# A change to a kernel

A Trainium2 kernel in Tile. Each change is traced through the code before it is run; then its result is given, and at the end why.

## The inputs

From the reference program:

~~~python
D_MODEL = 1024
BATCH = 1
SEQ = 256
DEPTH = 1
MIX_WIDTH = D_MODEL
MLA_WIDTH = MIX_WIDTH // 2
RET_WIDTH = MIX_WIDTH - MLA_WIDTH
MLA_HEADS = 4
MLA_NOPE_DIM = 128
MLA_ROPE_DIM = 64
MLA_QK_DIM = MLA_NOPE_DIM + MLA_ROPE_DIM
MLA_V_DIM = MLA_WIDTH // MLA_HEADS
MLA_Q_RANK = 256
MLA_KV_RANK = 128
Q_BLOCK = 128
RET_HEADS = 4
RET_HEAD_DIM = RET_WIDTH // RET_HEADS
RET_CHUNK = 128
MEM_TOKENS = 256
CROSS_HEADS = 4
CROSS_HEAD_DIM = D_MODEL // CROSS_HEADS
N_GROUPS = 4
EXPERTS_PER_GROUP = 8
N_EXPERTS = N_GROUPS * EXPERTS_PER_GROUP
TOP_K = 2
EXPERT_FF = 256
ROPE_BASE = 10000.0
EPS = 1e-6
NEG_INF = -1e30
IN_SPLITS = (MLA_Q_RANK, MLA_KV_RANK, MLA_ROPE_DIM, RET_WIDTH, RET_WIDTH, RET_WIDTH, RET_WIDTH)
IN_COLS = sum(IN_SPLITS)
DEPTH_2 = 2
HEAD_DIM = 64
FOX_HEADS = 8
FOX_WIDTH = FOX_HEADS * HEAD_DIM
POOL_GROUPS = 4
POOL_WINDOWS = (2, 4, 8, 16)
POOL_WIDTH = D_MODEL - FOX_WIDTH
POOL_GROUP_DIM = POOL_WIDTH // POOL_GROUPS
RWKV_HEADS = D_MODEL // HEAD_DIM
def setup_inputs(seed=0):
    out = dict(first_inputs(seed))
    for name, value in second_inputs(seed + 1).items():
        if name != "x":
            out[name + "_2"] = value
    return out
def setup_inputs(seed=0):
    import zlib
    import numpy as np
    out = dict(_drawn_inputs(seed))
    spreads = {}
    factors = {'mla_q_norm_g': 7.082,
     'mla_kv_norm_g': 8.0,
     'mla_q_qk_g': 8.0,
     'mla_k_qk_g': 8.0,
     'ret_gn_g': 13.815,
     'cross_norm_g': 8.0,
     'mem_norm_g': 4.01,
     'cross_q_qk_g': 4.271,
     'cross_k_qk_g': 4.673,
     'hy_f_bias_2': 21.808,
     'hy_q_gain_2': 118.944,
     'hy_k_gain_2': 123.4,
     'rw_k_k_2': 200.0,
     'rw_ln_b_2': 200.0,
     'moe_norm_g': 8.0,
     'router_b_group': 8.0,
     'router_b_expert': 8.0,
     'ffn_norm_2': 3.246,
     'hy_pool_scale_2': 33.063,
     'rw_w0_2': 3.654,
     'rw_w1_2': 8.0,
     'rw_w2_2': 8.0,
     'rw_a0_2': 2.776,
     'rw_a1_2': 3.354,
     'rw_a2_2': 3.321,
     'rw_k_a_2': 20.662,
     'rw_r_k_2': 2.979,
     'rw_ln_w_2': 44.842}
    for name, (base, spread) in spreads.items():
        noise = np.random.default_rng([zlib.crc32(name.encode()), seed]).standard_normal(out[name].shape)
        drawn = base * np.exp(spread * noise) if base else spread * noise
        out[name] = __import__('jax').numpy.asarray(drawn.astype(out[name].dtype))
    for name, factor in factors.items():
        out[name] = (out[name] * factor).astype(out[name].dtype)
    return out
~~~

## The kernel

This version passes the check below. Parts that the changes do not touch are left out, as marked.

~~~python
import math
from contextlib import ExitStack, contextmanager
from itertools import chain
import numpy as np
import concourse.bass as bass
import concourse.tile as tile
from concourse import mybir
F32 = mybir.dt.float32
F32R = mybir.dt.float32r
I32 = mybir.dt.int32
U32 = mybir.dt.uint32
AF = mybir.ActivationFunctionType
# ... lines 13 to 15 left out
P = 128
D = 1024
T = 256
# ... lines 19 to 103 left out
    def __init__(self, b, nk, tag, bufs, pool=None):
# ... lines 105 to 122 left out
class Norm:
    def __init__(self, b, x, gain, pool=None, tag="f"):
        self.b, self.x, self.gain = b, x, gain
        self.f = Feat(b, 8, tag, None if pool else b.nf, pool)
        self.ss = b.small.tile([P, 2, 2], F32, name=b.nm("nss"))
    def half(self, c):
        b = self.b
        for i in range(2 * c, 2 * c + 2):
# ... lines 131 to 134 left out
            for k in range(2):
                f1, f2 = self.f.k(2 * i + k)
                src = ps[:, k * T : (k + 1) * T]
                g = self.gain[:, 2 * i + k : 2 * i + k + 1]
# ... lines 139 to 157 left out
class Block:
    def __init__(self, ctx, tc, I, C, out, dbg=None, phases="ABCDEFG"):
        self.ctx, self.tc, self.nc, self.I, self.C, self.out = ctx, tc, tc.nc, I, C, out
# ... lines 161 to 163 left out
        self.wp = e(tc.tile_pool(name="wp", bufs=1))
# ... lines 165 to 171 left out
        self.held = {}
# ... lines 173 to 196 left out
            with tc.tile_pool(name="pC", bufs=1, reuse_waits="tile") as self.pp:
# ... lines 198 to 229 left out
    def t(self, shape, tag, bufs=1, dt=F32):
        pool = self.small if shape[-1] * (shape[1] if len(shape) > 2 else 1) <= 32 else self.side or self.pp
        return pool.tile(list(shape), dt, tag=tag, bufs=bufs, name=self.nm(tag))
    def s2(self, n, p=P):
        return self.pp.tile([P, 512], F32, tag="s2", bufs=self.n2, name=self.nm("s2"))[:p, :n]
    def s4(self, n, p=P):
        return self.pp.tile([P, 1024], F32, tag="s4", bufs=self.n4, name=self.nm("s4"))[:p, :n]
    def psa(self, w=512):
        return self.pa.tile([P, 512], F32, tag="acc", name=self.nm("acc"))[:, :w]
# ... lines 239 to 261 left out
    def ts(self, out, a, s1, s2=None, op0=ALU.mult, op1=None):
        if op1 is None:
            self.nc.vector.tensor_scalar(out, a, s1, None, op0)
        else:
            self.nc.vector.tensor_scalar(out, a, s1, s2, op0, op1)
# ... lines 267 to 363 left out
        at = 0
# ... lines 365 to 386 left out
    def norm_diag(self, x):
        out = []
        for t in range(2):
# ... lines 390 to 394 left out
            dg = self.t([P, P], "diag", 2)
            self.ts(dg, self.ident, r)
            out.append(dg)
# ... lines 398 to 403 left out
    def spread(self, rs):
        ps = self.psb(T)
        for t in range(2):
            dg = self.t([P, P], "diag", 2)
            self.nc.gpsimd.tensor_tensor(dg, self.ident, rs[t].broadcast_to([P, P]), ALU.mult)
            self.mm(ps[:, t * P : (t + 1) * P], self.ones, dg, True, True)
# ... lines 410 to 412 left out
    def ssq_heads(self, src, H, W):
# ... lines 414 to 418 left out
        sq = self.s2(512).rearrange("p (h w) -> p h w", h=H)
# ... lines 420 to 422 left out
    def rope_tables(self, rx):
# ... lines 424 to 430 left out
        ang = self.s2(2 * n).rearrange("p (t n) -> p t n", t=2)
        for t in range(2):
            self.ts(ang[:, t, :], inv, posf[:, t : t + 1])
        kk = self.s2(2 * n).rearrange("p (t n) -> p t n", t=2)
# ... lines 435 to 455 left out
    def rope(self, out, x, t, half, H, off):
        c = self.cos[:, t, off : off + half].unsqueeze(1).broadcast_to([P, H, half])
        s = self.sin[:, t, off : off + half].unsqueeze(1).broadcast_to([P, H, half])
        m = self.s2(H * 2 * half).rearrange("p (h w) -> p h w", h=H)
# ... lines 460 to 462 left out
        o = self.s2(H * 2 * half).rearrange("p (h w) -> p h w", h=H)
# ... lines 464 to 467 left out
    def softmax(self, ps, n, H, scale, diag=None):
        if diag is None:
            src = ps
        else:
            s = self.s2(H * n).rearrange("p (h n) -> p h n", h=H)
# ... lines 473 to 481 left out
        p = self.s2(H * n).rearrange("p (h n) -> p h n", h=H)
# ... lines 483 to 491 left out
        nc, I = self.nc, self.I
# ... lines 493 to 549 left out
    def junk(self):
        return self.s2(512).bitcast(mybir.dt.bfloat16)
    def lin_res(self, f, w, x, after=None, parts=((0, (0, 1), 0), (1, (0, 1), 1))):
# ... lines 553 to 563 left out
        nc, I = self.nc, self.I
# ... lines 565 to 669 left out
    def units(self, scores, turn, us, n, after=None):
# ... lines 671 to 714 left out
    def head_norm(self, dst, gain, c, todo, he):
        def go(t, ps):
            pv = ps.rearrange("p (h w) -> p h w", h=2)
            r = self.rstd(self.ssq_heads(pv, 2, 256), 1.0 / 256, he()[t])
            def late():
                n = self.t([P, 512], "rr", 4)
                for h in range(2):
                    self.stt(n[:, h * 256 : (h + 1) * 256], pv[:, h, :], r[:, h : h + 1], gain)
# ... lines 723 to 733 left out
        nc, I = self.nc, self.I
# ... lines 735 to 754 left out
        nc, I = self.nc, self.I
# ... lines 756 to 793 left out
    def cross_out(self, o, x, after=None):
# ... lines 795 to 813 left out
    def phase_c(self, x, o):
        nc, I = self.nc, self.I
        self.n2 = 4
        self.ring += [self.pp] * NPC
        ones = self.ones
        strict, iota = (self.pp.tile([P, n], F32, name="c_" + k) for k, n in (("strict", P), ("iota", 68)))
        wr = self.pp.tile([P, 8, 36], F32, name="wr")
        nc.gpsimd.dma_start(wr, I["router"].rearrange("(k p) c -> p k c", p=P))
        bb = self.vec_b(I["rowC"], 36, "rowC")
        for tl, k in ((strict, "strict"), (iota, "iota")):
            nc.gpsimd.dma_start(tl, self.C[k])
        gain = self.col["moe_norm_g"]
        for k in range(8):
            self.ts(wr[:, k, :], wr[:, k, :], gain[:, k : k + 1])
        xT = [self.t([P, 8, P], "xs", 2) for t in range(2)]
        ss = self.t([P, 2, 2], "ssC")
        pl = self.psb(72).rearrange("p (t e) -> p t e", t=2)
        def half(c):
            sl = slice(c * 512, c * 512 + 512)
            for t in range(2):
                ps = self.psb(512)
                for j in range(4):
                    self.tr(ps[:, j * P : (j + 1) * P], x[:, t, (4 * c + j) * P : (4 * c + j + 1) * P])
                pv = ps.rearrange("p (k c) -> p k c", k=4)
                if t:
                    nc.vector.tensor_copy(xT[t][:, 4 * c : 4 * c + 4, :], pv)
                else:
                    ins = nc.scalar.copy(xT[t][:, 4 * c : 4 * c + 4, :], pv)
                for k in range(4 * c, 4 * c + 4):
                    self.mm(pl[:, t, :], xT[t][:, k, :], wr[:, k, :], k == 0 and t == 0, k == 7)
            with self.tc.issue_after(ins.ins):
                for t in range(2):
                    self.act(self.junk()[:, :512], x[:, t, sl], AF.Square, accum_out=ss[:, t, c : c + 1])
        if o is None:
            half(0)
            half(1)
            self.ring += [self.pp] * 8
        else:
            with self.right("pS") as self.sp:
                self.cross_out(o, x, half)
                self.load_experts(NPC)
            self.po_.__exit__(None, None, None)
            p3 = self.right("pX")
            self.ring += [p3.__enter__()] * 8
        self.ring += [self.wp] * 5
        self.load_experts(31 + NPC - self.ahead)
        s2 = self.t([P, 2], "ssD")
        self.tt(s2, ss[:, :, 0], ss[:, :, 1], ALU.add)
        r = self.rstd(s2, 1.0 / D, EPS, self.small.tile([P, 2], F32, name="rC"))
        lg = self.pp.tile([P, 2, 36], F32, name="lg")
        self.tt(lg, pl, r.unsqueeze(2).broadcast_to([P, 2, 36]), ALU.mult)
        route = self.route(lg, bb, iota)
        A = next(route)
        pp = self.psb(64).rearrange("p (t e) -> p t e", t=2)
        self.mm(pp, strict, A, True, False)
        self.mm(pp[:, 1, :], ones, A[:, 0, :], False, True)
        pos = self.pp.tile([P, 2, 32], F32, name="pos")
        self.ts(pos, A, -1e6, 1e6, ALU.mult, ALU.add)
        self.tt(pos, pos, pp, ALU.add)
        def slots(g):
            m = self.t([P, 2, 4, 32], "Pm", 2)
            es = slice(4 * g, 4 * g + 4)
            for t in range(2):
                self.tt(m[:, t], pos[:, t, es].unsqueeze(2).broadcast_to([P, 4, 32]), iota[:, :32].unsqueeze(1).broadcast_to([P, 4, 32]), ALU.is_equal)
                ins = nc.vector.tensor_scalar(m[:, t], m[:, t], r[:, t : t + 1], None, ALU.mult)
            return m, ins.ins
        Pm, ins = slots(0)
        with self.tc.issue_after(ins):
            G = next(route)
            ri = self.t([P, 2], "ri", 1)
            nc.vector.reciprocal(ri, r)
            Gi = self.pp.tile([P, 2, 32], F32, name="Gi")
            self.tt(Gi, G, ri.unsqueeze(2).broadcast_to([P, 2, 32]), ALU.mult)
            over = self.pp.tile([P, 2, 32], F32, name="over")
            self.ts(over, pp, 32.0, op0=ALU.is_ge)
            self.tt(over, over, G, ALU.mult)
        acc = [self.psa(512) for _ in range(4)]
        for g in range(8):
            if g == 4:
                cnt = self.psb(32)
                with self.tc.issue_after(last.ins):
                    for t in range(2):
                        self.mm(cnt, ones, A[:, t, :], t == 0, t == 1)
                mx = self.pp.tile([P, 1], F32, name="mxc")
# ... lines 898 to 906 stand in the diff
                self.tt(PG[:, t], Pm[:, t], Gi[:, t, es].unsqueeze(2).broadcast_to([P, 4, 32]), ALU.mult)
            xs = self.t([P, 8, P], "xs", 2)
            def gather(b):
                ps = self.psb(256)
                for j in range(2):
                    k = 2 * b + j
                    for t in range(2):
                        self.mm(ps[:, j * P : (j + 1) * P], x[:, t, k * P : (k + 1) * P], Pm[:, t].rearrange("p e s -> p (e s)"), t == 0, t == 1)
                gb = gain[:, 2 * b : 2 * b + 2].unsqueeze(2).broadcast_to([P, 2, P])
                return nc.vector.tensor_tensor(xs[:, 2 * b : 2 * b + 2, :], ps.rearrange("p (k c) -> p k c", k=2), gb, ALU.mult)
            def up(k):
                w = self.expert(24 * g + 2 * k)
                for j in range(4):
                    self.mm(gu[32 * j : 32 * j + 32, :], xs[:, k, 32 * j : 32 * j + 32], w[j], k == 0, k == 7)
                self.load_experts(2)
            gather(0)
            gu = self.psb(512)
            for k in range(4):
                up(k)
                if k < 3:
                    got = gather(k + 1)
            pT = self.t([P, T], "pgT", 2)
            ps = self.psb(T)
            for t in range(2):
                self.tr(ps[:, t * P : (t + 1) * P], PG[:, t].rearrange("p e s -> p (e s)"))
# ... lines 932 to 937 stand in the diff
            hT = self.t([P, 2, P], "hT", 2)
            ps = self.psb(256)
            for k in range(2):
                self.tr(ps[:, k * P : (k + 1) * P], h[:, k * P : (k + 1) * P])
            self.act(hT, ps.rearrange("p (k c) -> p k c", k=2))
            for n in range(2):
                py = self.psb(512)
                for k in range(2):
                    w = self.expert(24 * g + 16 + 4 * n + 2 * k)
                    for j in range(4):
                        self.mm(py[32 * j : 32 * j + 32, :], hT[:, k, 32 * j : 32 * j + 32], w[j], k == 0, k == 1)
                    self.load_experts(2)
                y = self.s2(512)
                self.act(y, py)
                for t in range(2):
                    last = self.mm(acc[2 * t + n], pT[:, t * P : (t + 1) * P], y, g == 0, g == 7)
            if g < 7:
                with self.tc.issue_after(got.ins):
                    Pm, _ = slots(g + 1)
        for n in range(2):
            for t in range(2):
                sl = slice(n * 512, (n + 1) * 512)
                self.tt(x[:, t, sl], acc[2 * t + n], x[:, t, sl], ALU.add)
        if o is not None:
            p3.__exit__(None, None, None)
        return x
    def expert(self, i):
        w = [self.we.pop(i), self.we.pop(i + 1)]
        return [w[j // 2][:, j % 2, :] for j in range(4)]
    def overflow(self, x, r, gain, over, acc):
        nc = self.nc
        W = self.I["experts"].rearrange("(g n h) p c -> g n h p c", n=12, h=2)
        ov = over.rearrange("p t (g e) -> p t g e", e=4)
        hT = [self.t([P, 8, P], "xs", 2) for _ in range(2)]
        for t in range(2):
            dg = self.t([P, T], "pgT", 2)[:, :P]
            self.ts(dg, self.ident, r[:, t : t + 1])
            for b in range(2):
                ps = self.psb(512)
                for j in range(4):
                    self.mm(ps[:, j * P : (j + 1) * P], x[:, t, (4 * b + j) * P : (4 * b + j + 1) * P], dg, True, True)
                gb = gain[:, 4 * b : 4 * b + 4].unsqueeze(2).broadcast_to([P, 4, P])
                self.tt(hT[t][:, 4 * b : 4 * b + 4, :], ps.rearrange("p (k c) -> p k c", k=4), gb, ALU.mult)
        with self.tc.For_i(0, 8) as g:
            gd = bass.ds(g, 1)
            for e in range(4):
                col = self.t([P, 2], "ocol")
                for t in range(2):
                    nc.vector.tensor_copy(col[:, t : t + 1], ov[:, t, gd, e])
                h = self.s2(512).rearrange("p (b c) -> p b c", b=2)
                for b in range(2):
                    c0 = e % 2 * 512 + b * P
                    pg, pu = self.psb(T), self.psb(T)
                    for u, ps in enumerate((pg, pu)):
                        for k0 in (0, 4):
                            w = self.s2(512).rearrange("p (k f) -> p k f", k=4)
                            nc.sync.dma_start(w, W[gd, k0 : k0 + 4, e // 2, :, c0 + 256 * u : c0 + 256 * u + P].rearrange("g n p f -> p (g n) f"))
                            for t in range(2):
                                for k in range(4):
                                    self.mm(ps[:, t * P : (t + 1) * P], w[:, k, :], hT[t][:, k0 + k, :], k0 + k == 0 and t == 0, k0 + k == 7)
                    self.act(h[:, b, :], pg, AF.Silu)
                    self.tt(h[:, b, :], h[:, b, :], pu, ALU.mult)
                for n in range(2):
                    c0 = e % 2 * 512
                    ps = [self.psb(512) for _ in range(2)]
                    for b in range(2):
                        dn = self.s2(512)
                        nc.sync.dma_start(dn, W[gd, 8 + 2 * n + b, e // 2, :, c0 : c0 + 512].rearrange("g p f -> p (g f)"))
                        for t in range(2):
                            self.mm(ps[t], h[:, b, t * P : (t + 1) * P], dn, b == 0, b == 1)
                    for t in range(2):
                        y = self.s2(512)
                        self.ts(y, ps[t], col[:, t : t + 1])
                        self.mm(acc[2 * t + n], self.ident, y, False, False)
    def route(self, lg, bb, iota):
        nc = self.nc
        tl = lambda n, *s: self.pp.tile([P, *s], F32, name=n)
        red = nc.vector.tensor_reduce
        b2 = lambda ap, n: ap.unsqueeze(2).broadcast_to([P, 2, n])
        by4 = lambda ap: ap.rearrange("p t (g e) -> p t g e", g=4)
        of4 = lambda ap: ap.unsqueeze(3).broadcast_to([P, 2, 4, 8])
        def best(v, nm_):
            top, at = tl(nm_ + "m", 8), self.pp.tile([P, 8], U32, name=nm_ + "i")
            nc.vector.max(top, v)
            nc.vector.max_index(at, top, v)
            return at
        def softmax(v, n, nm_):
            mx, e, sm = tl(nm_ + "x", 2), tl(nm_ + "e", 2, n), tl(nm_ + "s", 2)
            red(mx, v, AX.X, ALU.max)
            self.tt(e, v, b2(mx, n), ALU.subtract)
            self.act(e, e, AF.Exp)
            red(sm, e, AX.X, ALU.add)
            nc.vector.reciprocal(sm, sm)
            self.tt(e, e, b2(sm, n), ALU.mult)
            return e
        gl, el = lg[:, :, :4], lg[:, :, 4:]
        gbi, eb, out, lm, sb, A, G = (tl(n, 2, w) for n, w in (("gbi", 8), ("eb", 32), ("gout", 4), ("lm", 32), ("sb", 32), ("A", 32), ("G", 32)))
        nc.vector.memset(gbi, 2 * NEG)
        both = range(2)
        self.tt(gbi[:, :, :4], gl, bb[:, :4].unsqueeze(1).broadcast_to([P, 2, 4]), ALU.add)
        self.tt(eb, el, bb[:, 4:].unsqueeze(1).broadcast_to([P, 2, 32]), ALU.add)
        gi = [best(gbi[:, t], f"g{t}") for t in both]
        for t in both:
            self.ts(out[:, t], iota[:, :4], gi[t][:, :1], NEG, ALU.not_equal, ALU.mult)
        self.tt(by4(sb), by4(eb), of4(out), ALU.add)
        ei = [best(sb[:, t], f"e{t}") for t in both]
        for t in both:
            self.ts(A[:, t], iota[:, :32], ei[t][:, :1], op0=ALU.is_equal)
        for t in both:
            last = nc.vector.scalar_tensor_tensor(A[:, t], iota[:, :32], ei[t][:, 1:2], A[:, t], ALU.is_equal, ALU.add)
        yield A
        self.tt(by4(lm), by4(el), of4(out), ALU.add)
        gp = softmax(gl, 4, "gp")
        for t in both:
            self.stt(gp[:, t], iota[:, :4], gi[t][:, :1], gp[:, t], ALU.is_equal)
        gw = tl("gw", 2)
        red(gw, gp, AX.X, ALU.add)
        p = softmax(lm, 32, "ep")
        self.tt(G, p, A, ALU.mult)
# ... lines 1057 to 1085 left out
    def phase_d(self, x, with_ffn):
        nc, I = self.nc, self.I
        I = {k[:-2]: v for k, v in I.items() if k.endswith("_2")}
# ... lines 1089 to 1122 left out
        def pools():
            for g in range(0, 4, 2):
# ... lines 1125 to 1129 left out
                pl = self.s2(512)
# ... lines 1131 to 1202 left out
        for h0 in range(0, 8, 4):
# ... lines 1204 to 1210 left out
            z = self.s2(512).rearrange("p (b c) -> p b c", b=2)
# ... lines 1212 to 1216 left out
    def phase_f(self, x, with_ffn):
        nc = self.nc
        I = {k[3:-2]: v[0] for k, v in self.I.items() if k.startswith("rw_")}
# ... lines 1220 to 1235 left out
        dg = self.norm_diag([x[:, 0, :], x[:, 1, :]])
# ... lines 1237 to 1239 left out
        for b in range(4):
            ps = self.psb(512)
            for k in range(2):
                for t in range(2):
                    self.mm(ps[:, k * T + t * P : k * T + (t + 1) * P], x[:, t, (2 * b + k) * P : (2 * b + k + 1) * P], dg[t], True, True)
# ... lines 1245 to 1258 left out
        def mix(i, f=None, blocks=range(0, 8, 2)):
            f = f or self.new_f()
            for b in blocks:
                xm = self.s2(512).rearrange("p (k c) -> p k c", k=2)
# ... lines 1263 to 1283 left out
        def low_split(ps, func, n):
            u = self.s2(T, n)
# ... lines 1286 to 1390 left out
        def k_evac(j, ps):
            sl = slice(2 * j, 2 * j + 2)
            sq, am, bo = self.s2(512), self.s2(512), self.s2(512)
# ... lines 1394 to 1400 left out
            nx = self.s2(512).rearrange("p (t h w) -> p t h w", t=2, h=4)
# ... lines 1402 to 1426 left out
        be = fmt(0)
# ... lines 1428 to 1463 left out
        for s in range(31):
            n, m = 31 - s, s + 1
            pr = self.s2(n * m).rearrange("p (a b) -> p a b", a=n)
# ... lines 1467 to 1559 left out
        held = {}
# ... lines 1561 to 1567 left out
        gb = [[self.s2(512) for _ in range(2)] for _ in range(2)]
# ... lines 1569 to 1578 left out
        for hb in range(2):
            sl = slice(hb * 512, (hb + 1) * 512)
            ln = [self.s2(512) for _ in range(2)]
# ... lines 1582 to 1669 left out
        self.held = held
# ... lines 1671 to 1678 left out
        self.held = {}
# ... lines 1680 to 1700 left out
    def ffn(self, x, l):
        nc, I = self.nc, self.I
# ... lines 1703 to 1707 left out
        acc = [self.psa(512) for _ in range(4)]
        n = F // 256
        def down(c, h12):
# ... lines 1711 to 1716 left out
            for b, t, m in steps:
                self.mm3(
                    acc[2 * t + m],
# ... lines 1720 to 1724 left out
        for c in range(n):
# ... lines 1726 to 1736 left out
            h = self.s2(512)
# ... lines 1738 to 1746 left out
        for t in range(2):
            for m in range(2):
                sl = slice(m * 512, (m + 1) * 512)
                self.stt(x[:, t, sl], acc[2 * t + m], rx[t], x[:, t, sl], ALU.mult, ALU.add)
        return x
    def group_norm(self, ps, H, W, eps, engines=2, root=False):
# ... lines 1753 to 1766 left out
        y = self.s2(512)
# ... lines 1768 to 1789 left out
    arrays, I, C = {}, {}, {}
# ... lines 1791 to 1795 left out
        I[name] = nc.dram_tensor(f"in_{name}_dram", a.shape, mybir.dt.from_np(a.dtype), kind="ExternalInput").ap()
# ... lines 1797 to 1805 left out
~~~

## The check

Each version is built for the chip and then run in the instruction-level simulator with its race detector on. The run must end, and the outputs must be finite and agree with the reference within bounds. A version can fail by a data race, a semaphore race, a deadlock, NaN or inf, wrong values, a read of memory that it has not written, or a refusal by the build. The simulator fills memory that was never written with NaN and refuses most reads of bytes that still belong to an earlier tile. Tile gives a tile its slot at its first write; tiles of one tag take their slots in the order in which the code first writes them, while other ready work may be reordered; a deadlock over slots is found when the kernel is built. The race detector takes semaphore waits and drains, with what follows from them, as order. Queue order serves between TensorE's matmuls and transposes, except in the row-tile case below; on another engine it does not order a compute instruction's write after an earlier compute instruction's read, whatever the distance. It also counts as data races, when nothing orders them, two engines on one PSUM bank and 32-partition quadrant, reads included; two matmuls from different row tiles of one tiling mode into one bank and quadrant; and two Pool instructions in which different Q7 cores both read or both write the same 16 partitions, the cores being counted from each operand's start partition. A wait on an engine's compute instruction covers its earlier compute instructions. Most reads of SBUF or PSUM bytes last written under another tensor's name are refused, padding included.

## Change 1, to the kernel above

~~~diff
--- before.py
+++ after.py
@@ -898,9 +898,6 @@
                 nc.vector.tensor_reduce(mx, cnt, AX.X, ALU.max)
                 mxi = self.pp.tile([P, 1], I32, name="mxi")
                 nc.vector.tensor_copy(mxi, mx)
-                most = nc.values_load(mxi[0:1, 0:1], min_val=0, max_val=T)
-                with self.tc.If(most > 32):
-                    self.overflow(x, r, gain, over, acc)
             es = slice(4 * g, 4 * g + 4)
             PG = self.t([P, 2, 4, 32], "PG", 2)
             for t in range(2):
@@ -932,6 +929,10 @@
             nc.vector.tensor_copy(pT, ps)
             for k in range(4, 8):
                 up(k)
+            if g == 7:
+                most = nc.values_load(mxi[0:1, 0:1], min_val=0, max_val=T)
+                with self.tc.If(most > 32):
+                    self.overflow(x, r, gain, over, acc)
             h = self.s2(512)
             self.act(h[:, :256], gu[:, :256], AF.Silu)
             self.tt(h[:, :256], h[:, :256], gu[:, 256:], ALU.mult)
~~~

### Trace

1. The diff, hunk by hunk.
   - Hunk 1 removes `most = nc.values_load(mxi[0:1, 0:1], ...)`, `with self.tc.If(most > 32)` and `self.overflow(x, r, gain, over, acc)` from the `g == 4` block. `cnt`, `mx` and `mxi` stay there.
   - Hunk 2 inserts the same three lines under `if g == 7:`, after `for k in range(4, 8): up(k)` and before `h = self.s2(512)`. Touched, among others: SBUF tags `"xs"` (2 slots), `"pgT"` (2 slots), `"s2"` (`self.n2 = 4`), the PSUM tiles of `psb`, the four `acc` tiles, `mxi`, `over`.

2. `mxi`. It is written at `g == 4` by `nc.vector.tensor_copy(mxi, mx)` under its own name in `self.pp` and read at `g == 7`. The write precedes the read and no other tile has that name. `over`, `r` and `gain` are written before the loop, and `x` is not updated inside it. All four reads find their data.

3. Tiles live across the `If`. The block is scheduled as one unit, with nothing from outside interleaved, so a tile written before it and read after it keeps its slot throughout.
   - Old place, top of trip 4: `cnt` is finished after `tensor_reduce`; `xs`, `pT`, `gu`, `py` of trip 3 are all consumed. Only `Pm`, `acc` and the named tiles cross.
   - New place, middle of trip 7: `pT` (written by `nc.vector.tensor_copy(pT, ps)`, read by `self.mm(acc[2 * t + n], pT[...], y, ...)`), `gu` (written in `up`, read by `self.act(h[:, :256], gu[:, :256], AF.Silu)`) and `acc` cross.

4. Tag `"xs"`. Does `hT = [self.t([P, 8, P], "xs", 2) for _ in range(2)]` get both slots? Trip 7's `xs` is last read in `up(7)`, which stands directly before the inserted lines; trip 6's is long finished. Both slots are free, and this suspicion closes on the loop `for k in range(4, 8): up(k)`.

5. Tag `"pgT"`. Trip 7's `pT` holds one slot, leaving one. `dg = self.t([P, T], "pgT", 2)[:, :P]` is made for `t = 0`, read by 8 matmuls, then made again for `t = 1`. The two lifetimes do not overlap: the second `self.ts(dg, ...)` waits for the matmuls on the first, all inside the block. One slot serves both, since a slot is given at the first write.

6. Tag `"s2"`. `h` of trip 7 is first written after the block, and `y` of trip 6 was read by its `acc` matmuls. All 4 slots are available as before; the block needs `h` plus one of `w`, `dn`, `y` at least.

7. PSUM count. The Trainium skill, "PSUM — Partial Sum Buffer", gives 8 banks of 2 KiB per partition. Each tile is padded to a bank. `acc` is 4 × 512 fp32 = 4 banks, so `psb` has at most 4. The definition of `psb` and its slot count are left out.
   - `gu` now holds one for the whole block: at most 3 remain.
   - First part of `overflow`: one `ps` at a time, each released by `self.tt(hT[t]...)`. Need 1.
   - Gate and up: `pg, pu = self.psb(T), self.psb(T)`. `pg` is read by the Silu activation into `h`, `pu` by the following `tt`. At most 2 together.
   - Down: `ps = [self.psb(512) for _ in range(2)]`. At `b == 0` both `ps[0]` and `ps[1]` are written, and neither is read until `b == 1` ends. Need exactly 2.
   - Total need is `gu` + 2 = 3. The main loop itself needs only `gu` plus one `ps`, so the passing code shows at least 2 slots, not 3. With 3 or 4 the block fits. With 2, `ps[1]` would find both held, by `ps[0]` and by `gu`, whose reader follows the block: a possible deadlock, found at build. The printed lines show room for 4 and do not show fewer.

8. `gu` data and bits. Its group ended at `up(7)`. Overflow's first-of-group matmuls go to other live tiles, and live tiles never share a bank, so `gu` is untouched until the Silu reads it.

9. `acc` flags. Trip 0 starts the groups with `g == 0`. Overflow adds with `self.mm(acc[2 * t + n], self.ident, y, False, False)`. Trip 7's closing matmuls, `g == 0, g == 7`, stand after the inserted lines, so the additions still fall inside the open group. By the same skill page, a matmul without the first flag adds where the bit is set, and trip 0 set all 512 columns on 128 partitions. Only the order of fp32 additions changes. All these writers are TensorE with 128-row operands, so queue order serves.

10. Waits removed at `g == 4`. The block boundary there is gone. Every access around it goes through tiles with tracked dependencies: `cnt` is released after `tensor_reduce`, `PG` follows `Pm` and `Gi`. The expert loads of trips 4 to 7 come from `load_experts`, whose body is left out; trip 7's down weights stay live across the block in ring slots that `overflow` does not use, as it loads its weights into `"s2"`.

11. Weighing. No printed line shows a certain fault. The riskiest point is slot supply inside the block with `gu` and `pT` held: `"pgT"` closes on the sequential use of `dg`, and PSUM needs 3 of up to 4 banks at `ps = [self.psb(512) for _ in range(2)]`. A deadlock at build is the possible failure if `psb` has only 2 slots. The forecast is a pass.

Verdict before the run: it passes the check (chance of passing: 66 in 100).

### Result

The version deadlocked.

~~~text
DeadlockException: Deadlock detected!
Tile w_1248_4784 (needed by I-4785, InstDMACopy from kernel.py::302) is waiting for a slot of tag 'w' of pool 'wp' (bufs=5); all of that tag's slots are held by w_1213_4636, w_1216_4654, w_1219_4672, w_1222_4690, w_1239_4739.
Tile pgT_1059_3972 (needed by I-3969, BassTileConditionalBlock from kernel.py::934) is waiting for a slot of tag 'pgT' of pool 'pC' (bufs=2); only 1 of that tag's slots is held (by pgT_1055_3934), but this control-flow block can't start until as many are free as its body uses.
If the tiles on a line above must be live at the same time, raise bufs= for their tag or give some of them another tag.
  line 1802, in kernel: with tile.TileContext(nc, schedule_with_timeline_sim=True) as tc:
~~~

## Trying a fix

The second line names the fault: the conditional block at kernel.py::934 needs tag 'pgT' (bufs=2) for pgT_1059, while pgT_1055 holds one slot. `overflow` makes `dg` twice, so its body rotates over both slots, and the block starts only when both are free. Trip 7's `pT` holds one: it is written before `If` and read after it by the `acc` matmuls. Neither can go first. Placing `If` after `nc.vector.tensor_copy(pT, ps)` set this off. The 'w' line, I-4785 against five held tiles, is likely only prefetch stuck behind the block. A repair can give the block both slots or give `dg` another tag. `gu` likewise crosses it, against a body with many `psb` tiles. Moving the block before trip 7's `xs`, `gu` and `pT` clears every such tag; renaming `dg` clears only one.

~~~diff
--- before.py
+++ after.py
@@ -900,4 +900,8 @@
                 nc.vector.tensor_copy(mxi, mx)
             es = slice(4 * g, 4 * g + 4)
+            if g == 7:
+                most = nc.values_load(mxi[0:1, 0:1], min_val=0, max_val=T)
+                with self.tc.If(most > 32):
+                    self.overflow(x, r, gain, over, acc)
             PG = self.t([P, 2, 4, 32], "PG", 2)
             for t in range(2):
@@ -930,8 +934,4 @@
             for k in range(4, 8):
                 up(k)
-            if g == 7:
-                most = nc.values_load(mxi[0:1, 0:1], min_val=0, max_val=T)
-                with self.tc.If(most > 32):
-                    self.overflow(x, r, gain, over, acc)
             h = self.s2(512)
             self.act(h[:, :256], gu[:, :256], AF.Silu)
~~~

At the top of trip 7 all readers of trip 6's `xs`, `pT`, `gu` and `py` precede the block, and trip 7's successors follow it in tag order. Only `Pm`, `acc` and named tiles cross, as at the passing place in trip 4. The closing `acc` matmuls still come later. The remaining risk is the unprinted `load_experts` ring, which near its end may prefetch other weights; the block uses none of those slots, so a pass is likely. Chance of passing: 88 in 100.

The patched version passed the check.

The run confirms that a block placed before trip 7's `pT` gets its slots; it was not run on a chip. Whether `gu` would also have blocked it was not shown. The patch cures the fault and gives up the place after `up(7)`. "Only `Pm`, `acc` and named tiles cross" is false: trip 7's first weights cross too, since `w = self.expert(24 * g + 2 * k)` pops them before that trip's first `self.load_experts(2)`.

## Why change 1 failed

The rule comes from the message: a control-flow block starts only when as many slots of a tag are free as the tiles allocated in its body use, and slots that the body reuses in turn still count at entry. Before the change the block stood at the top of trip 4, after the last readers of trip 3's `pT` and before trip 4's own, so both `"pgT"` slots could be free.

On a chip. The build stops while the instructions are being ordered, so no program exists and nothing reaches a chip.

The trace in hindsight. Step 5 went wrong: "One slot serves both, since a slot is given at the first write." It applied the rule for straight-line code inside a `tc.If` body without checking how such a block claims slots. Step 3 had already noted that the block is one scheduling unit and that `pT` crosses it.

Step 7 used the same peak-liveness count ("Total need is `gu` + 2 = 3"), so it closed nothing. The message names no PSUM tag, but the patched version also puts the block before `gu` is written, so whether `psb` was short as well stayed untested. Step 6 counted the same way in "the block needs `h` plus one of `w`, `dn`, `y` at least": the body writes more than four `"s2"` tiles in turn, so it uses all 4 slots, and its conclusion rests on all 4 being free. Step 3's "Only `Pm`, `acc` and the named tiles cross" is false for the old place: trip 4's first expert weights cross there too. Step 4 holds: both `"xs"` slots could be free at the block. Step 11 ranked PSUM as a live risk and wrongly dismissed `"pgT"`.

To carry over. When a control-flow block such as `tc.If` is placed or moved, list each tag its body allocates and compare the slots the body uses with `bufs` minus the tiles written before the block and read after it. Sequential reuse inside the body did not lower the demand here: two `"pgT"` tiles needed both slots free at entry.
